# A change to a kernel

A Trainium2 kernel in raw Bass. Each change is traced through the code before it is run; then its result is given, and at the end why.

## The inputs

From the reference program:

~~~python
D_MODEL = 1024
BATCH = 1
SEQ = 256
DEPTH = 2
MEM_TOKENS = 256
GRID_W = 64
A_HEADS = 4
A_HEAD_DIM = D_MODEL // 8
A_WIDTH = A_HEADS * A_HEAD_DIM
A_CONV = 5
A_CHUNK = 128
B_HEADS = 8
B_HEAD_DIM = D_MODEL // 16
B_WIDTH = B_HEADS * B_HEAD_DIM
NA_ROWS = 8
NA_COLS = 16
C_HEADS = 8
C_HEAD_DIM = D_MODEL // 16
C_WIDTH = C_HEADS * 2 * C_HEAD_DIM
Q_BLOCK = 128
X_HEADS = 4
X_HEAD_DIM = D_MODEL // X_HEADS
FFN_HIDDEN = -(-8 * D_MODEL // (3 * 256)) * 256
ROPE_THETA = 10000.0
LN_EPS = 1e-5
DEEPNORM_ALPHA = (2 * DEPTH) ** 0.25
DEEPNORM_BETA = (8 * DEPTH) ** -0.25
N_EVEN = (DEPTH + 1) // 2
N_ODD = DEPTH // 2
EVEN_IN = 4 * A_WIDTH + 4 * A_HEADS + 3 * B_WIDTH
STATE_NEG = -1e30
CTX_LEN = 256
HEAD_DIM = 64
GROUP_W = D_MODEL // 4
N_HEADS = GROUP_W // HEAD_DIM
N_KV_HEADS = N_HEADS // 2
GQ = N_HEADS // N_KV_HEADS
KV_W = N_KV_HEADS * HEAD_DIM
IN_W = 5 * GROUP_W + 2 * (GROUP_W + 2 * KV_W)
SHORT_CONV = 3
CONF_CONV = 31
WINDOW = 128
N_EXPERTS = 16
EPS = 1e-6
def setup_inputs(seed=0):
    out = dict(first_inputs(seed))
    for name, value in second_inputs(seed + 1).items():
        if name != "x":
            out[name + "_2"] = value
    return out
def setup_inputs(seed=0):
    import zlib
    import numpy as np
    out = dict(_drawn_inputs(seed))
    spreads = {}
    factors = {'even_rpb': 8.0,
     'odd_lambda': 7.376,
     'odd_subln_g': 7.491,
     'ada_b_2': 3.68,
     'norm1_g_2': 8.0,
     'norm2_g_2': 45.183,
     'conv_b_b_2': 64.0,
     'conv_ln_g_2': 200.0,
     'conv_ln_b_2': 200.0,
     'sink_2': 8.0,
     'q_norm_g_2': 189.024,
     'k_norm_g_2': 64.0,
     'final_g_2': 200.0,
     'conv_b_w_2': 3.478}
    for name, (base, spread) in spreads.items():
        noise = np.random.default_rng([zlib.crc32(name.encode()), seed]).standard_normal(out[name].shape)
        drawn = base * np.exp(spread * noise) if base else spread * noise
        out[name] = __import__('jax').numpy.asarray(drawn.astype(out[name].dtype))
    for name, factor in factors.items():
        out[name] = (out[name] * factor).astype(out[name].dtype)
    return out
~~~

## The kernel

This version passes the check below. Parts that the changes do not touch are left out, as marked.

~~~python
import math
from contextlib import ExitStack
import numpy as np
import concourse.bass as bass
from concourse import mybir
F32 = mybir.dt.float32
F32R = mybir.dt.float32r
ALU = mybir.AluOpType
ACT = mybir.ActivationFunctionType
AX = mybir.AxisListType
P = 128
D = 1024
KC = D // P
SEQ = 256
T2 = SEQ // P
DEPTH = 2
A_HEADS, A_CONV = 4, 5
B_HEADS = 8
# ... lines 19 to 31 left out
NE = 16
# ... lines 33 to 63 left out
    def block(key, mat, n0, n1, kc=KC):
# ... lines 65 to 67 left out
    def matrix(key, mat, kc=KC):
# ... lines 69 to 87 left out
    for layer in range(DEPTH):
# ... lines 89 to 109 left out
    for layer in range(DEPTH):
# ... lines 111 to 144 left out
    def mark(self, kind, key, n=1):
        self.count[kind] = self.count.get(kind, 0) + n
        assert (kind, key) not in self.seen, (kind, key)
# ... lines 148 to 150 left out
def build(nc, w, out, table, stop=None):
# ... lines 152 to 158 left out
    for key, _ in units:
# ... lines 160 to 174 left out
    with ExitStack() as ctx:
# ... lines 176 to 190 left out
        xT, xT_r = both("xT", [P, KC, 2 * SEQ])
# ... lines 192 to 201 left out
        bank = [ctx.enter_context(nc.psum_tensor(f"bank{i}", [P, 512], F32)) for i in range(8)]
# ... lines 203 to 216 left out
        ident = con("ident")
# ... lines 218 to 255 left out
        xhat = area(8192, 4, D)
# ... lines 257 to 270 left out
        gain = sb("gain", [P, 2, KC, 2])
# ... lines 272 to 275 left out
        bias_e = sb("bias_e", [P, 2, NE])
        spread = area(6144, 4, KC, 16)
        shifted = area(6656, 2, KC, NE)
# ... lines 279 to 289 left out
        moe_pick, moe_pick_g = area(7680, 4, P), area(5120, 4, P)
        moe_silu = area(12800, 2, 512)
        def turned_rows(k):
            return xT[:, k % 4, :].rearrange("p (c k) -> p c k", c=4)
        def scalar_tiles(layer, kind, ts):
            return ts[:len(ts) // 2]
        def ctx_hat(t):
            return xT[:, 4 * (t - 2):4 * (t - 2) + 4, 0:SEQ]
        last_sum_banks = (6, 7, 0, 1, 2, 3, 4, 5)
        def sums_of(layer):
            return [(t + 2 * s, nb) for t in range(2) for nb in range(2) for s in range(2 if layer == 0 else 1)]
        def shift(layer, k):
            return mods_all[:, layer, 24 * k:24 * k + 8, :]
        LO, HI = 0, 1
        S = {k: sem(k) for k in EVENTS}
        MOE = ("pick", "xg_full", "xt", "g_full", "g_sb", "quarters", "silu", "hid", "ht_full", "ht_sb", "y_sb",
               "sum_full", "sum_free", "one", "one2", "loads")
        M = [{k: sem(f"moe{layer}_{k}") for k in MOE + (("rows_full", "rows_sb") if layer == 0 else ())} for layer in range(DEPTH)]
# ... lines 308 to 315 left out
        def signal(kind, key, n=1):
            marks.mark(kind, key, n)
            return S[kind], n
        def after(kind, key):
            return S[kind], marks.value(kind, key)
# ... lines 321 to 367 left out
        def full(key):
            b, n = fills[key]
            return bank_full[b], n
        def freed(key):
            return bank_free[fills[key][0]], 1
        def bank_of(key):
            return bank[fills[key][0]]
        block = ctx.enter_context(nc.Block())
        def unit(stage, i, q, k, scale, v, y, keys=256, bias=None, sink_at=None, size=512, parts=None):
# ... lines 377 to 379 left out
        na_units = [unit("na", h, [half(b_qkT, h // 2, h % 2)], [[half(b_qkT, 4 + h // 2, h % 2)]], 64 ** -0.5,
                         [b_v[:, kb, 64 * h:64 * h + 64] for kb in range(2)],
                         [(y1T[64 * (h % 2):64 * (h % 2) + 64, 4 + h // 2, :], 64 * (h % 2))],
                         bias=nab[:, :, h, :], parts=[tuple(v[64 * (h % 2):64 * (h % 2) + 64, 4 + h // 2] for v in (x_hi, y1_lo))]) for h in range(B_HEADS)]
# ... lines 384 to 424 left out
        def _(pe):
# ... lines 426 to 432 left out
            def dense_bank(key):
                dense[0] += 1
                return open_bank(key, dense[0] % 4)
# ... lines 436 to 446 left out
            def filled_now(key):
                b, n = fills[key]
                last_fill[0] = (bank_full[b], n)
                return bank_full[b], 1
# ... lines 451 to 470 left out
            def project_T_halves(key, src, width=512, new_bank=dense_bank, half_ready=None):
                out_banks = [new_bank(key + ("out", j)) for j in range(width // 256)]
                last_out[key] = key + ("out", len(out_banks) - 1)
                for h in range(2):
# ... lines 475 to 477 left out
                    for j, b in enumerate(out_banks):
# ... lines 479 to 485 left out
                        if h == 1:
                            mm.then_inc(*filled_now(key + ("out", j)))
# ... lines 488 to 492 left out
            def project_rows_halves(key, src, new_bank=dense_bank):
                out_banks = [new_bank(key + ("out", t)) for t in range(T2)]
                last_out[key] = key + ("out", T2 - 1)
                for h in range(2):
                    u, hi, lo = split_weights(key, h)
                    for t in range(T2):
# ... lines 499 to 503 left out
                        if h == 1:
                            mm.then_inc(*filled_now(key + ("out", t)))
# ... lines 506 to 510 left out
            def project_rows_tiles(key, src):
                out_banks = [open_bank(key + ("out", t), 4 + t) for t in range(T2)]
                last_out[key] = key + ("out", T2 - 1)
                for h in range(2):
                    u, hi, lo = split_weights(key, h)
                    for t in range(T2):
# ... lines 517 to 521 left out
                        if h == 1:
                            mm.then_inc(*filled_now(key + ("out", t)))
# ... lines 524 to 529 left out
            def rows_by_tile(keys, src, half_there, before_tile):
                parts = {}
                for t in range(T2):
                    for i, key in enumerate(keys):
# ... lines 534 to 546 left out
                        mm.then_inc(*filled_now(key + ("out", t)))
# ... lines 548 to 551 left out
            def project_rows(key, src, kc=KC, new_bank=dense_bank, ready=None, tile_ready=None):
# ... lines 553 to 572 left out
                for t in range(T2):
# ... lines 574 to 579 left out
                    mm.then_inc(*filled_now(key + ("out", t)))
# ... lines 581 to 612 left out
            def to_T(key, rows, tiles, new_bank=dense_bank):
                for t in tiles:
                    for h in range(2):
# ... lines 616 to 618 left out
                        mm.then_inc(*filled_now(key + (t, h)))
# ... lines 620 to 635 left out
            def turn(u):
                pe.wait_ge(*after("probs", u["key"]))
                pr = probs_of(u)
                for part in range(u["keys"] // 256):
# ... lines 640 to 645 left out
                    mm.then_inc(*filled_now(key))
# ... lines 647 to 673 left out
            pe.wait_ge(*after("xT", ("in", T2 - 1, 1)))
# ... lines 675 to 728 left out
            pe.wait_ge(*after("xT", ("mem", T2 - 1, 1)))
# ... lines 730 to 744 left out
            def norm_T(i, tiles=range(T2), two_banks=False):
                for t in tiles:
                    for h in range(2):
# ... lines 748 to 751 left out
                        mm.then_inc(*filled_now(("xT", i, t, h)))
            def ada_rows(l, g, h):
# ... lines 754 to 765 left out
                else:
                    mm.then_inc(*filled_now(key))
                for j in range(4):
                    last_reader[unit_at[key + (h, j)]] = last_fill[0] if h else (half_read, halves_read[0])
            def ada_T(l, g):
# ... lines 771 to 774 left out
                mm.then_inc(*filled_now(("modsT", l, g)))
            second_halves(("even_out",))
            for layer in range(DEPTH):
                if layer == 1:
# ... lines 779 to 781 left out
                    def half_there(t, h):
                        pe.wait_ge(*after("xT", (2, t, h)))
                    rows_by_tile([("odd_in", 4), ("odd_in", 5)], x_parts, half_there, tile_there)
                    for b in range(4):
                        project_T(("odd_in", b), x_parts)
                        for j in range(2):
# ... lines 788 to 790 left out
                            pe.matmul(r[:, :], con("rot32"), raw.rearrange("p a b -> p (a b)"), start=True, stop=True)\
                              .then_inc(*filled_now(("rot", i)))
                    pe.wait_ge(*after("rope_out", 7))
                    pe.wait_ge(*after("proj", ("odd_in", 5, "out", 1)))
                    def diff_scores(u):
                        for m in range(2):
# ... lines 797 to 801 left out
                            mm.then_inc(*filled_now(("s",) + u["key"] + (m,)))
                    def value_rows(u):
# ... lines 804 to 809 left out
                        mm.then_inc(*filled_now(("o",) + u["key"]))
                    def turn_o(t):
                        for g in range(2):
# ... lines 813 to 816 left out
                            mm.then_inc(*filled_now(("oT", g, t)))
# ... lines 818 to 841 left out
                def rows_turned(i):
                    return lambda h: pe.wait_ge(*after("xT", (i, T2 - 1, h)))
# ... lines 844 to 872 left out
                if layer == DEPTH - 1:
                    project_rows(("down", layer, 0), hid_T, FC, ready=hidden_ready)
                    for t in (2, 3):
                        pe.wait_ge(*after("xhat", (0, 0, t)))
                    for j in range(4):
# ... lines 878 to 882 left out
                        mm.then_inc(*filled_now(("hc", j)))
# ... lines 884 to 890 left out
            for layer in range(DEPTH):
# ... lines 892 to 894 left out
                def gate_rows_of(kind):
                    for s in range(seqs):
                        pe.wait_ge(*after("diag", (layer, kind, s)))
                        for h in range(2):
                            b = dense_bank(("gbc", layer, kind, s, h))
                            pe.matmul(b[:, :], con("ones"), (diag, diag_2)[s][:, 4 * h:4 * h + 4, :].rearrange("p a b -> p (a b)"),
                                      start=True, stop=True).then_inc(*filled_now(("gbc", layer, kind, s, h)))
                def gate_slots():
                    banks = [dense_bank(("gbc", layer, 1, h)) for h in range(2)]
                    for s in range(seqs):
                        pe.wait_ge(*after("diag", (layer, 1, s)))
                        for h in range(2):
                            mm = pe.matmul(banks[h][:, :], sel[:, s] if seqs == 2 else con("ones"),
                                           diag_2[:, 4 * h:4 * h + 4, :].rearrange("p a b -> p (a b)"), start=(s == 0), stop=(s == seqs - 1))
                            if s == seqs - 1:
                                mm.then_inc(*filled_now(("gbc", layer, 1, h)))
                        if s < seqs - 1:
                            mm.then_inc(*signal("diag_read", layer))
                            keep_busy(2)
                def chunk_half(name, b, wb, at, s, first):
                    for c in range(KC):
                        if not first and name == "bv0" and c % 2 == 0:
                            pe.wait_ge(*after("hT_odd" if c // 2 % 2 else "hT", (layer, 0, c // 2)))
# ... lines 918 to 957 stand in the diff
                    b = dense_bank(("c", layer, name))
                    for c in range(KC):
                        for v in range(2):
                            at = HD * (2 * v + j)
                            mm = pe.matmul(b[HD * v:HD * v + HD, 0:n_tok], wb(c)[:, at:at + HD], xT[:, c, 0:n_tok],
                                           start=(c == 0), stop=(c == KC - 1))
                    mm.then_inc(*filled_now(("c", layer, name)))
                def values2(name, wb, at):
                    b = dense_bank(("c", layer, name))
                    for t in range(4):
                        for c in range(KC):
                            mm = pe.matmul(b[:, P * t:P * t + P], xT[:, c, P * t:P * t + P], wb(c)[:, at:at + P],
                                           start=(c == 0), stop=(c == KC - 1))
                    mm.then_inc(*filled_now(("c", layer, name)))
                def square_sums2(names):
                    for name in names:
# ... lines 974 to 977 left out
                        pe.matmul(b[:, 0:n], con("blk64"), sq[:, i, 0:n], start=True, stop=True).then_inc(*filled_now(("qss", layer, name)))
                def rotations(names):
                    for name in names:
                        pe.wait_ge(*(after("proj", ("qk", layer, name)) if name[0] == "c" else after("rms", ("qk", layer, name))))
                        b = open_bank(("rot2", layer, name), ROT_BANK[name])
                        pe.matmul(b[:, 0:SEQ], con("rot16"), qk[:, QK_AT[name], 0:SEQ], start=True, stop=True)\
                          .then_inc(*filled_now(("rot2", layer, name)))
                def turn_conv():
                    for c in range(2):
                        pe.wait_ge(*after("uconv", (layer, c)))
                    for tp in range(seqs):
                        b = open_bank(("u", layer, tp), tp)
                        for t in range(2):
                            for c in range(2):
                                mm = pe.transpose(b[:, 256 * t + P * c:256 * t + P * c + P],
                                                  sig[:, c, (2 * tp + t) * P:(2 * tp + t + 1) * P], ident)
                        mm.then_inc(*filled_now(("u", layer, tp)))
# ... lines 995 to 1000 stand in the diff
                            square_sums2(("dq0", "dq1"))
                        chunk(blk + "k0", wb, 2 * P, 2 * SEQ)
                        values2(blk + "v", wb, 3 * P)
                        if blk == "c":
                            square_sums2(("dk0",))
                            rotations(("cq0", "cq1"))
                        if blk == "d":
                            gate_rows_of(0)
                            pe.wait_ge(*after("spread", layer))
                            b = dense_bank(("refold", layer))
# ... lines 1011 to 1014 left out
                            for s in range(seqs):
                                at = 4 * KC + NE * s
                                mm = pe.matmul(b[:, at:at + NE], con("ones"), shifted[:, s, 0, :], start=True, stop=True)
                            mm.then_inc(*filled_now(("refold", layer)))
                    elif blk == "ab":
# ... lines 1020 to 1025 left out
                        pe.wait_ge(*after("rope_out", ("qk", layer, "dk0")))
# ... lines 1027 to 1037 left out
                for c in range(2):
# ... lines 1039 to 1041 left out
                    mm.then_inc(*filled_now(("ub", layer, c)))
# ... lines 1043 to 1058 left out
                def turn_rows(k):
# ... lines 1060 to 1064 left out
                    mm.then_inc(*filled_now(("xr", layer, k)))
                def route(k):
# ... lines 1067 to 1071 left out
                    mm.then_inc(*(signal("routed", (layer, k)) if k < 2 * n_half - 1 else filled_now(("logits", layer))))
                for nb in range(2):
                    wb = w_block(("out2", layer, nb))
                    for t in tiles:
# ... lines 1076 to 1079 left out
                        mm.then_inc(*filled_now(("out2", layer, nb, "out", t)))
# ... lines 1081 to 1096 left out
                mm.then_inc(*filled_now(("affT", layer)))
# ... lines 1098 to 1103 left out
                mm.then_inc(*filled_now(("posT", layer)))
# ... lines 1105 to 1107 left out
                m, G, order = M[layer], experts_per_group(layer), moe_units(layer)
                U = len(order)
                n_sum = 2 * len(tiles)
# ... lines 1111 to 1150 left out
                def gather(i):
                    pe.wait_ge(m["pick"], i + 1)
                    pe.wait_ge(m["sum_free"], n_sum * i)
# ... lines 1154 to 1160 left out
                def gather_rows(i):
                    pe.wait_ge(m["pick"], i + 1)
                    pe.wait_ge(m["sum_free"], n_sum * i)
# ... lines 1164 to 1175 left out
                def scatter_part(i, part, last=False):
                    if part == 0:
                        pe.wait_ge(m["y_sb"], 2 * i + 2)
                    for n in range(part * n_sum // 4, (part + 1) * n_sum // 4):
                        if not last and part * n_sum >= 8 and n % seqs == 0:
                            pe.wait_ge(m["sum_free"], n_sum * i + n_sum + n + seqs - 2)
# ... lines 1182 to 1215 left out
                pe.wait_ge(m["g_sb"], NE // G)
# ... lines 1217 to 1219 left out
        def _(sp):
# ... lines 1221 to 1234 left out
            for key, view in units:
# ... lines 1236 to 1239 left out
                if key[0] == "experts":
                    layer = key[1]
                    m, G, order = M[layer], experts_per_group(layer), moe_units(layer)
# ... lines 1243 to 1251 left out
                    def read_through(n):
                        sp.wait_ge(m["quarters"], n)
                        sp.sem_inc(m["loads"], 1)
# ... lines 1255 to 1318 left out
        def _(pool):
# ... lines 1320 to 1379 left out
            for layer in range(DEPTH):
# ... lines 1381 to 1408 left out
                pool.sem_inc(*signal("short", layer))
# ... lines 1410 to 1414 left out
        def _(act):
# ... lines 1416 to 1445 left out
            def evac(key, dst, func=ACT.Copy):
# ... lines 1447 to 1455 left out
                act.sem_inc(*freed(key))
                if projected and key == last_out[block_key]:
                    follow(block_key)
            def done(kind, key):
                act.sem_inc(*signal(kind, key))
# ... lines 1461 to 1483 left out
            def exps(u, scale_in=True):
# ... lines 1485 to 1489 left out
                for t in range(2):
                    if u["bias"] is None:
# ... lines 1492 to 1494 left out
                        scale = u["scale"]
                    else:
                        src, scale = pr[:, t, :], 1.0
                    link(act.activation(pr[:, t, :], src, ACT.Exp, bias=small[:, m, t:t + 1], scale=scale,
                                        accum_out=small[:, m, 2 + t:3 + t]))
                    if u["bias"] is None and (parts == 2 or t == 1):
                        act.sem_inc(*freed(key))
# ... lines 1502 to 1538 left out
            act.activation(g_tmp, g_tmp, ACT.Exp, scale=-1.0).then_inc(*signal("gate_exp", 0))
# ... lines 1540 to 1550 left out
            act.sem_inc(*freed(("gate_cols",)))
# ... lines 1552 to 1593 left out
            for layer in range(DEPTH):
                if layer == 1:
# ... lines 1596 to 1598 left out
                    for t in range(T2):
                        for b in (4, 5):
# ... lines 1601 to 1603 left out
                            act.sem_inc(*freed(key))
# ... lines 1605 to 1619 left out
                    def diff_exps(u):
                        act.wait_ge(*after("nmax", u["key"]))
                        for m in range(2):
                            for t in range(2):
                                key = ("s",) + u["key"] + (m,)
                                link(act.activation(diff_probs(u, m)[:, t, :], bank_of(key)[:, 256 * t:256 * t + 256], ACT.Exp,
                                                    bias=small[:, u["n"] % 2, 2 * m + t:2 * m + t + 1], scale=u["scale"],
                                                    accum_out=small[:, u["n"] % 2, 4 + 2 * m + t:5 + 2 * m + t]))
                            act.sem_inc(*freed(key))
# ... lines 1629 to 1645 left out
                    for t in range(T2):
                        for g in range(2):
                            act.wait_ge(*full(("oT", g, t)))
                            act.activation(x_hi[:, 4 * g:4 * g + 4, P * t:P * t + P], bank_of(("oT", g, t))[:, :].rearrange("p (a b) -> p a b", a=4),
                                           ACT.Copy, scale=lam[:, 6:7]).then_inc(*signal("y_hi", (g, t)))
# ... lines 1651 to 1680 left out
                for k in range(FC // 2):
# ... lines 1682 to 1688 left out
                    act.sem_inc(*freed(key))
# ... lines 1690 to 1727 left out
            for layer in range(DEPTH):
# ... lines 1729 to 1742 left out
                def tile_root(key, t):
                    act.wait_ge(*after("mean_sq", ("rows", key, t)))
                    act.activation(std[:, t:t + 1], mv[:, t, 1:2], ACT.Sqrt).then_inc(*signal("rstd", ("tile", key, t)))
                def tile_squares(key, ts):
                    act.activation(small[:, 0, 15:16], con("ones")[:, 0:1], ACT.Sqrt)
# ... lines 1748 to 1776 stand in the diff
                        act.wait_ge(*full(key))
                        for c in (2 * j, 2 * j + 1):
                            ins = act.activation(xT[:, c, 0:SEQ], bank_of(key)[:, 256 * (c % 2):256 * (c % 2) + 256],
                                                 ACT.Identity, bias=shift(layer, 0)[:, c, 0:1], scale=gain[:, 0, c, 0:1])
                        link(ins)
                        act.sem_inc(*freed(key))
                        done("hT", (layer, 0, j))
# ... lines 1784 to 1786 left out
                for i in range(2):
# ... lines 1788 to 1790 left out
                    act.sem_inc(*freed(key))
# ... lines 1792 to 1798 left out
                        n, i = n_tok if name[1] == "q" else 2 * SEQ, int(name[2])
                        act.wait_ge(*(after("u_in2", (layer, i)) if name[1] == "q" else full(("qss", layer, f"dq{i}"))))
                        act.activation(sq[:, i, 0:n], qk[:, QK_AT[name], 0:n], ACT.Square).then_inc(*signal("sq", (layer, name)))
                def roots(names):
                    for name in names:
# ... lines 1804 to 1809 stand in the diff
                squares(("dq0", "dq1"))
                gate_rows()
                key = ("refold", layer)
                act.wait_ge(*full(key))
                for j in range(2):
# ... lines 1815 to 1817 left out
                link(act.activation(bias_e[:, 0:seqs, :].rearrange("p s e -> p (s e)"), bank_of(key)[:, at:at + NE * seqs], ACT.Copy))
                act.sem_inc(*freed(key))
# ... lines 1820 to 1822 left out
                squares(("dk0",))
# ... lines 1824 to 1828 left out
                roots(("dk0",))
# ... lines 1830 to 1832 left out
                def ah_evac(i):
# ... lines 1834 to 1837 left out
                    act.sem_inc(*freed(key))
                    done("ab_in", (layer, 4 + i))
                def conv_out():
                    act.wait_ge(*full(("ub", layer, 1)))
                    for c in range(2):
# ... lines 1843 to 1846 left out
                        act.sem_inc(*freed(key))
# ... lines 1848 to 1860 left out
                for k in range(2 * len(tiles)):
                    nb, t = divmod(k, len(tiles))
                    if nb and t < tiles[-1]:
                        act.wait_ge(*after("x2", (layer, 0, t)))
                        act.activation(xhat[:, t, :], x[:, t, :], ACT.Square, accum_out=mv[:, t, 0:1]).then_inc(*signal("ssq_act", (layer, 1, t)))
# ... lines 1866 to 1870 left out
                    act.sem_inc(*freed(key))
# ... lines 1872 to 1878 left out
                for t in tiles[-2:]:
                    act.wait_ge(*after("mean_sq", ("root", layer, t)))
                    act.activation(xhat[:, t, :].rearrange("k (c p) -> k c p", c=KC), x[:, t, :].rearrange("k (p c) -> k c p", c=KC),
                                   ACT.Identity, scale=rstd[:, t:t + 1]).then_inc(*signal("rows_hat", (layer, t)))
                gate_slots()
                m, G = M[layer], experts_per_group(layer)
# ... lines 1885 to 1888 left out
                def group(i, more=True):
# ... lines 1890 to 1893 left out
                    act.wait_ge(m["sum_free"], 2 * len(tiles) * i + 2 * len(tiles))
# ... lines 1895 to 1909 left out
            act.activation(x[:, 1, :], xhat[:, 3, :], ACT.Identity, scale=rstd[:, 1:2]).then_inc(*signal("xr", "final"))
        @block.vector
        def _(dve):
# ... lines 1913 to 1917 left out
            def done(kind, key):
                dve.sem_inc(*signal(kind, key))
            def drop(key):
                dve.sem_inc(*freed(key))
            def ada_T(l, g):
# ... lines 1923 to 1926 left out
                bias = cols[:, at:at + 16].rearrange("p (j q) -> p j q", j=4).unsqueeze(3).to_broadcast([P, 4, 4, 2])
# ... lines 1928 to 1941 left out
            def residual_norm(i, key, first_tile_T=False, by_tile=False):
# ... lines 1943 to 1950 left out
                for t in range(T2):
# ... lines 1952 to 1955 left out
                    dve.tensor_scalar(mv[:, t, 1:2], mv[:, t, 1:2], LN_EPS, None, ALU.add).then_inc(*signal("var", (i, t)))
# ... lines 1957 to 1991 left out
            def maxima(u):
# ... lines 1993 to 1996 left out
                for part in range(parts):
                    key = ("s",) + u["key"] + (part,)
                    dve.wait_ge(*full(key))
                    ts = slice(0, 2) if parts == 1 else slice(part, part + 1)
# ... lines 2001 to 2003 left out
                        link(dve.scalar_tensor_tensor(pr[:, ts, 0:n], src[:, :, 0:n], u["scale"], u["bias"][:, ts, :], ALU.mult, ALU.add))
                        if n < u["keys"]:
                            link(dve.tensor_scalar(pr[:, ts, n:], src[:, :, n:], u["scale"], None, ALU.mult))
# ... lines 2007 to 2009 left out
                scale = u["scale"] if u["bias"] is None else 1.0
                if u["sink"] is not None:
                    if scale != 1.0:
                        link(dve.tensor_scalar(small[:, m, 6:8], small[:, m, 6:8], scale, None, ALU.mult))
                        scale = 1.0
# ... lines 2015 to 2057 left out
            def gates():
                dve.wait_ge(*after("gate_b_in", 0))
                dve.wait_ge(*after("xT", ("mem", T2 - 1, 1)))
# ... lines 2061 to 2069 left out
                dve.tensor_scalar(g_tmp, g_tmp, 1.0, None, ALU.add).then_inc(*signal("gate_ln1", 0))
# ... lines 2071 to 2166 left out
            for layer in range(DEPTH):
                n0 = 3 * layer
                if layer == 1:
# ... lines 2170 to 2200 left out
                        link(dve.tensor_scalar(small[:, m, 0:4], small[:, m, 12:16], -u["scale"], None, ALU.mult))
# ... lines 2202 to 2229 left out
                    dve.tensor_scalar(o_var, o_ssq, 1.0 / P, LN_EPS, ALU.mult, ALU.add).then_inc(*signal("var", "diff"))
# ... lines 2231 to 2269 left out
                if layer == DEPTH - 1:
# ... lines 2271 to 2279 left out
                    dve.tensor_scalar(mv[:, 2:4, 1], mv[:, 2:4, 0], 1.0 / D, EPS, ALU.mult, ALU.add).then_inc(*signal("ssq2", "ctx"))
                    dve.wait_ge(*after("rstd", "ctx"))
                    link(dve.reciprocal(rstd[:, 2:4], std[:, 2:4]))
                    for t in (2, 3):
                        dve.tensor_scalar(ctx_hat(t), x[:, t, :].rearrange("p (c k) -> p c k", c=4), rstd[:, t:t + 1], None, ALU.mult)\
                           .then_inc(*signal("xhat", (0, 0, t)))
                    for j in range(4):
                        key = ("hc", j)
                        dve.wait_ge(*full(key))
                        for c in (2 * j, 2 * j + 1):
                            ins = dve.tensor_scalar(xT[:, c, SEQ:2 * SEQ], bank_of(key)[:, 256 * (c % 2):256 * (c % 2) + 256], gain[:, 0, c, 1:2],
                                                    shift(0, 0)[:, c, 1:2], ALU.mult, ALU.add)
                        link(ins)
                        drop(key)
                    done("hT_odd", "ctx")
                residual_norm(n0 + 2, ("down", layer), first_tile_T=(layer == 0))
                if layer == 0:
# ... lines 2297 to 2313 stand in the diff
                        ins = dve.scalar_tensor_tensor(xhat[:, t, :], x[:, t, :], 1.0, x[:, t, :], ALU.mult, ALU.mult,
                                                       accum_out=mv[:, t, 0:1])
                link(ins)
                dve.wait_ge(*after("ssq_act", (layer, kind)))
                dve.tensor_scalar(mv[:, 0:len(ts), 1], mv[:, 0:len(ts), 0], 1.0 / D, EPS, ALU.mult, ALU.add)\
                   .then_inc(*signal("ssq2", (layer, kind)))
                dve.wait_ge(*after("rstd", ("n2", layer, kind) if layer != "final" else "final"))
                link(dve.reciprocal(rstd[:, 0:len(ts)], std[:, 0:len(ts)]))
                if layer != "final":
                    for t in ts:
                        dve.tensor_scalar(xhat[:, t, :], x[:, t, :], rstd[:, t:t + 1], None, ALU.mult)\
                           .then_inc(*signal("xhat", (layer, kind, t)))
            dve.wait_ge(*after("x_ready", (5, 1)))
            dve.wait_ge(*after("sink_in", 0))
            for layer in range(DEPTH):
                seqs = 2 if layer == 0 else 1
                n_tok = SEQ * seqs
                tiles = range(2 * seqs)
# ... lines 2332 to 2338 stand in the diff
                        dve.wait_ge(*full(key))
                        for c in (2 * j, 2 * j + 1):
                            ins = dve.tensor_scalar(xT[:, c, 0:SEQ], bank_of(key)[:, 256 * (c % 2):256 * (c % 2) + 256], gain[:, 0, c, 0:1],
                                                    shift(layer, 0)[:, c, 0:1], ALU.mult, ALU.add)
                        link(ins)
                        drop(key)
                        done("hT_odd", (layer, 0, j))
# ... lines 2346 to 2348 left out
                link(dve.memset(u_pad[:, :, :, SEQ + PAD_B:SEQ + 2 * PAD_B], 0.0))
                done("zero", ("z", layer))
                for i in range(2):
                    dve.wait_ge(*after("u_in", (layer, "v", i)))
                    dve.wait_ge(*after("u_in", (layer, "g", i)))
# ... lines 2354 to 2359 stand in the diff
                    link(dve.tensor_scalar(y, u_pad[:, i, 0:seqs, 0:SEQ], col("conv_b", at), col("conv_bb", 2 * layer + i), ALU.mult, ALU.add))
                    for j in range(1, CONV_B):
                        link(dve.scalar_tensor_tensor(y, u_pad[:, i, 0:seqs, j:j + SEQ], col("conv_b", at + 2 * j), y, ALU.mult, ALU.add))
                    done("uconv", (layer, i))
                def rotate(names):
                    for name in names:
# ... lines 2366 to 2371 left out
                        link(dve.tensor_tensor(v, v, rtmp[:, 0, :], ALU.add))
                        done("rope_out", ("qk", layer, name))
                dve.wait_ge(*full(("gbc", layer, 0, seqs - 1, 1)))
                for names, others in ((("dq0", "dq1"), ("cq0", "cq1")), (("dk0",), ("ck0",))):
                    for i, name in enumerate(names):
# ... lines 2377 to 2379 left out
                        link(dve.tensor_scalar(qvar[:, i, 0:n], bank_of(key)[:, 0:n], 1.0 / HD, EPS, ALU.mult, ALU.add))
# ... lines 2381 to 2397 left out
                dve.tensor_scalar(mv[:, 0:len(tiles), 1], mv[:, 0:len(tiles), 1], EPS, None, ALU.add).then_inc(*signal("uvar", layer))
# ... lines 2399 to 2412 left out
                def root_of(t):
                    dve.tensor_scalar(mv[:, t, 1:2], mv[:, t, 0:1], 1.0 / D, EPS, ALU.mult, ALU.add).then_inc(*signal("mean_sq", (layer, t)))
# ... lines 2415 to 2417 left out
                def rows_hat(t):
                    dve.tensor_scalar(xhat[:, t, :].rearrange("k (c p) -> k c p", c=KC), x[:, t, :].rearrange("k (p c) -> k c p", c=KC),
                                      rstd[:, t:t + 1], None, ALU.mult).then_inc(*signal("xhat", (layer, 1, t)))
                L = len(tiles)
# ... lines 2422 to 2479 left out
                m, G = M[layer], experts_per_group(layer)
                n_sum = 2 * L
                dve.sem_inc(m["sum_free"], n_sum)
                def picks(i):
                    for s in range(seqs):
                        ts = slice(2 * s, 2 * s + 2)
# ... lines 2486 to 2513 left out
                def mean_of(t):
                    dve.wait_ge(*after("ssq_act", (next_key, 0, t)))
                    dve.tensor_scalar(mv[:, t, 1:2], mv[:, t, 0:1], 1.0 / D, EPS, ALU.mult, ALU.add).then_inc(*signal("mean_sq", ("rows", next_key, t)))
# ... lines 2517 to 2519 left out
                def scaled_rows(t):
                    root_in(t)
                    dve.tensor_scalar(xhat[:, t, :], x[:, t, :], rstd[:, t:t + 1], None, ALU.mult).then_inc(*signal("xhat", (1, 0, t)))
                def add_sum(i, n, bank_at):
                    t, nb = sums_of(layer)[n]
                    xs = x[:, t, 512 * nb:512 * nb + 512]
                    dve.wait_ge(m["sum_full"], n_sum * i + n + 1)
                    dve.tensor_tensor(xs, xs, bank[bank_at][:, :], ALU.add).then_inc(m["sum_free"], 1)
                def sums(i):
# ... lines 2529 to 2543 stand in the diff
                        mean_of(1)
                        root_in(0)
                        root_in(1)
                        done("mean_sq", "root")
# ... lines 2548 to 2560 stand in the diff
                        picks(i + 1)
                    if before:
                        sums(i - 1)
                    for nb in range(2):
                        dve.wait_ge(m["silu"], 2 * i + nb + 1)
# ... lines 2566 to 2576 left out
                with dve.Fori(1, NE // G - 1) as i:
                    group(i)
                group(NE // G - 1, more=False)
# ... lines 2580 to 2589 left out
        at, n = CONSTS[name]
# ... lines 2591 to 2660 left out
~~~

## The check

Each version is built for the chip and then run in the instruction-level simulator with its race detector on. The run must end, and the outputs must be finite and agree with the reference within bounds. A version can fail by a data race, a semaphore race, a deadlock, NaN or inf, wrong values, a read of memory that it has not written, or a refusal by the build. The simulator fills memory that was never written with NaN and refuses most reads of bytes that still belong to an earlier tile.

## Change 1, to the kernel above

~~~diff
--- before.py
+++ after.py
@@ -918,40 +918,37 @@
                         mm = pe.matmul(b[:, SEQ * s:SEQ * s + SEQ], wb(c)[:, at:at + P], xT[:, c, SEQ * s:SEQ * s + SEQ],
                                        start=(first and c == 0), stop=(not first and c == KC - 1))
                     return mm
+                def turn_hidden(s):
+                    for t in (2 * s, 2 * s + 1):
+                        pe.wait_ge(*after("xhat", (layer, 0, t)))
+                    for j in range(4):
+                        b = dense_bank(("h", layer, s, j))
+                        for c in (2 * j, 2 * j + 1):
+                            for t in range(T2):
+                                mm = pe.transpose(b[:, 256 * (c % 2) + P * t:256 * (c % 2) + P * t + P], xhat[:, 2 * s + t, P * c:P * c + P], ident)
+                        mm.then_inc(*filled_now(("h", layer, s, j)))
                 if layer == 0:
                     wb0 = w_block(("in2", layer, "b"))
                     early = [(name, at, open_bank(("c", layer, name), 4 + i)) for i, (name, at) in enumerate((k, v) for k, v in CHUNKS.items() if k[0] == "b")]
                     pe.wait_ge(*after("hT_odd", "ctx"))
                     for name, at, b in early:
                         chunk_half(name, b, wb0, at - IN2_BLOCKS[0][1], 1, True)
-                    for t in range(T2):
-                        pe.wait_ge(*after("xhat", (layer, 0, t)))
-                    for j in range(4):
-                        b = dense_bank(("h", layer, 0, j))
-                        for c in (2 * j, 2 * j + 1):
-                            for t in range(T2):
-                                mm = pe.transpose(b[:, 256 * (c % 2) + P * t:256 * (c % 2) + P * t + P], xhat[:, t, P * c:P * c + P], ident)
-                        mm.then_inc(*filled_now(("h", layer, 0, j)))
+                    turn_hidden(0)
                     for name, at, b in early:
                         chunk_half(name, b, wb0, at - IN2_BLOCKS[0][1], 0, False)\
                             .then_inc(bank_full[fills[("c", layer, name)][0]], 1)
                         last_fill[0] = full(("c", layer, name))
                 else:
-                    for t in range(4):
-                        pe.wait_ge(*after("xhat", (layer, 0, t)))
-                    for c in range(KC):
-                        b = dense_bank(("h", layer, 0, c))
-                        for t in range(4):
-                            mm = pe.transpose(b[:, P * t:P * t + P], xhat[:, t, P * c:P * c + P], ident)
-                        mm.then_inc(*filled_now(("h", layer, 0, c)))
-                def chunk_there(c):
-                    pe.wait_ge(*after("hT_odd" if c % 2 else "hT", (layer, 0, c)))
+                    turn_hidden(0)
+                def chunk_there(c, s):
+                    if c % 2 == 0:
+                        pe.wait_ge(*after("hT_odd" if c // 2 % 2 else "hT", (layer, s, c // 2)))
                 def chunk(name, wb, at, n=n_tok):
                     key = ("c", layer, name)
                     b = open_bank(key, LATE_BANK[name]) if name in LATE_BANK else dense_bank(key)
                     for c in range(KC):
-                        if layer and name == "bv0":
-                            chunk_there(c)
+                        if layer and name in ("bv0", "dk0"):
+                            chunk_there(c, 1 if name == "dk0" else 0)
                         mm = pe.matmul(b[:, 0:n], wb(c)[:, at:at + P], xT[:, c, 0:n], start=(c == 0), stop=(c == KC - 1))
                     mm.then_inc(*filled_now(("c", layer, name)))
                 def queries(name, wb, j):
@@ -995,6 +992,8 @@
                 for blk, n0, n1 in IN2_BLOCKS:
                     wb = wb0 if (layer, blk) == (0, "b") else w_block(("in2", layer, blk))
                     if blk in "dc":
+                        if layer and blk == "d":
+                            turn_hidden(1)
                         for i in range(2):
                             queries(f"{blk}q{i}", wb, i)
                         if blk == "c":
@@ -1748,29 +1747,30 @@
                     for k, t in enumerate(ts):
                         act.wait_ge(*after("x2", (0 if key == 1 else DEPTH - 1, 1, t)))
                         act.activation(xhat[:, t, :], x[:, t, :], ACT.Square, accum_out=mv[:, t, 0:1]).then_inc(*signal("ssq_act", (key, 0, t)))
-                        if k:
+                        if k % 2:
                             tile_root(key, ts[k - 1])
-                    tile_root(key, ts[-1])
+                            tile_root(key, t)
                 def norm_rows(kind, ts):
                     squares_of(layer, kind, ts)
                     act.wait_ge(*after("ssq2", (layer, kind)))
                     act.activation(std[:, 0:len(ts)], mv[:, 0:len(ts), 1], ACT.Sqrt).then_inc(*signal("rstd", ("n2", layer, kind)))
-                def hidden_T(kind, ns):
-                    for c in range(0, KC, 2):
-                        act.wait_ge(*full(("h", layer, kind, c)))
-                        for s in range(ns):
-                            ins = act.activation(xT[:, c, SEQ * s:SEQ * s + SEQ], bank_of(("h", layer, kind, c))[:, SEQ * s:SEQ * s + SEQ],
-                                                 ACT.Identity, bias=shift(layer, kind)[:, c, s:s + 1], scale=gain[:, kind, c, s:s + 1])
+                def hidden_T(s):
+                    for j in (0, 2):
+                        key = ("h", layer, s, j)
+                        act.wait_ge(*full(key))
+                        for c in (2 * j, 2 * j + 1):
+                            ins = act.activation(xT[:, c, SEQ * s:SEQ * s + SEQ], bank_of(key)[:, 256 * (c % 2):256 * (c % 2) + 256],
+                                                 ACT.Identity, bias=shift(layer, 0)[:, c, s:s + 1], scale=gain[:, 0, c, s:s + 1])
                         link(ins)
-                        act.sem_inc(*freed(("h", layer, kind, c)))
-                        done("hT", (layer, kind, c))
+                        act.sem_inc(*freed(key))
+                        done("hT", (layer, s, j))
                 if layer:
-                    tile_squares(layer, [t for t, nb in sums_of(0) if nb])
+                    tile_squares(layer, list(range(4)))
                 else:
                     norm_rows(0, range(T2))
                 act.wait_ge(*after("mods", layer))
                 if layer:
-                    hidden_T(0, 2)
+                    hidden_T(0)
                 else:
                     for j in (0, 2):
                         key = ("h", layer, 0, j)
@@ -1804,6 +1804,8 @@
                         n, i = n_tok if name[1] == "q" else 2 * SEQ, int(name[2])
                         act.wait_ge(*after("ssq", ("qk", layer, name)))
                         act.activation(qvar[:, i, 0:n], qvar[:, i, 0:n], ACT.Sqrt).then_inc(*signal("rstd", ("qk", layer, name)))
+                if layer:
+                    hidden_T(1)
                 for name in ("dq0", "dq1", "dk0"):
                     qk_evac(name)
                 evac(("c", layer, "dv"), v2[:, :, 1, :])
@@ -2297,17 +2299,16 @@
                     norm_T(n0 + 2, [1])
             if stop:
                 return
-            def hidden_T(layer, kind, ns):
-                for c in range(1, KC, 2):
-                    key = ("h", layer, kind, c)
+            def hidden_T(layer, s):
+                for j in (1, 3):
+                    key = ("h", layer, s, j)
                     dve.wait_ge(*full(key))
-                    for s in range(ns):
-                        span = slice(SEQ * s, SEQ * s + SEQ)
-                        ins = dve.tensor_scalar(xT[:, c, span], bank_of(key)[:, span], gain[:, kind, c, s:s + 1],
-                                                shift(layer, kind)[:, c, s:s + 1], ALU.mult, ALU.add)
+                    for c in (2 * j, 2 * j + 1):
+                        ins = dve.tensor_scalar(xT[:, c, SEQ * s:SEQ * s + SEQ], bank_of(key)[:, 256 * (c % 2):256 * (c % 2) + 256],
+                                                gain[:, 0, c, s:s + 1], shift(layer, 0)[:, c, s:s + 1], ALU.mult, ALU.add)
                     link(ins)
                     drop(key)
-                    done("hT_odd", (layer, kind, c))
+                    done("hT_odd", (layer, s, j))
             def norm_rows(layer, kind, ts):
                 for t in ts:
                     if t not in scalar_tiles(layer, kind, ts):
@@ -2332,7 +2333,7 @@
                 if not layer:
                     norm_rows(layer, 0, range(T2))
                 if layer:
-                    hidden_T(layer, 0, 2)
+                    hidden_T(layer, 0)
                 else:
                     for j in (1, 3):
                         key = ("h", layer, 0, j)
@@ -2354,6 +2355,8 @@
                     a, b = (v[:, i, 0:n_tok].rearrange("p (s k) -> p s k", k=SEQ) for v in (sig, sq))
                     link(dve.tensor_tensor(u_pad[:, i, 0:seqs, PAD_B:PAD_B + SEQ], a, b, ALU.mult))
                     done("u_in2", (layer, i))
+                if layer:
+                    hidden_T(layer, 1)
                 for i in range(2):
                     y = sig[:, i, 0:n_tok].rearrange("p (s k) -> p s k", k=SEQ)
                     at = 62 * layer + i
@@ -2529,15 +2532,16 @@
                     for n in range(n_sum):
                         add_sum(i, n, 6 + n % 2)
                 def last_sums():
-                    i, ready = NE // G - 1, []
-                    for n, (t, nb) in enumerate(sums_of(layer)):
-                        add_sum(i, n, last_sum_banks[n])
+                    i, added, at = NE // G - 1, [0], {s: n for n, s in enumerate(sums_of(layer))}
+                    def add_half(t, nb):
+                        add_sum(i, at[t, nb], last_sum_banks[at[t, nb]])
+                        added[0] += 1
                         if nb:
-                            dve.wait_ge(m["sum_free"], n_sum * (i + 1) + n + 1)
+                            dve.wait_ge(m["sum_free"], n_sum * (i + 1) + added[0])
                             done("x2", (layer, 1, t))
-                            ready.append(t)
-                        if n == 5:
-                            mean_of(ready[0])
+                    for t in range(T2):
+                        for nb in range(2):
+                            add_half(t, nb)
                     if layer:
                         mean_of(0)
                         link(dve.tensor_tensor(xhat[:, 3, :], x[:, 1, :], final_row, ALU.mult))
@@ -2548,13 +2552,18 @@
                         dve.scalar_tensor_tensor(x[:, 0, :], x[:, 0, :], rstd[:, 0:1], final_row, ALU.mult, ALU.mult)\
                            .then_inc(*signal("x_ready", ("final", 0)))
                     else:
-                        mean_of(ready[1])
-                        scaled_rows(ready[0])
-                        mean_of(ready[2])
-                        scaled_rows(ready[1])
-                        mean_of(ready[3])
-                        scaled_rows(ready[2])
-                        scaled_rows(ready[3])
+                        mean_of(0)
+                        add_half(2, 0)
+                        mean_of(1)
+                        scaled_rows(0)
+                        scaled_rows(1)
+                        add_half(2, 1)
+                        for nb in range(2):
+                            add_half(3, nb)
+                        mean_of(2)
+                        mean_of(3)
+                        scaled_rows(2)
+                        scaled_rows(3)
                 def group(i, before=True, more=True):
                     dve.wait_ge(m["g_full"], i + 1)
                     if more:
~~~

### Trace

1. The hunks, in order.
   - PE: new `turn_hidden(s)` waits for two `xhat` tiles and transposes them into four dense banks, keys `("h", layer, s, j)`. Layer 0 calls it for s=0. Layer 1's four-tile loop, with its wait on all four `xhat` marks, becomes `turn_hidden(0)`. `chunk_there` gets an `s`, and `dk0` now waits for s=1.
   - PE: layer 1 calls `turn_hidden(1)` at the start of block "d".
   - ACT: `tile_squares` takes the roots in pairs over tiles 0 to 3. `hidden_T(s)` evacuates j = 0, 2.
   - ACT: `hidden_T(1)` stands before the d evacuations.
   - DVE: `hidden_T(layer, s)` evacuates j = 1, 3. The first call is changed to match, and a second follows the `u_in2` products.
   - DVE: `last_sums` adds by tile instead of by n, touching `sum_full`, `sum_free`, `x2`, `mv`, `xhat` and PSUM sum banks.

2. Keys and shapes of `turn_hidden`. For s=1, j=3 the chunks are c=6,7, the rows are `xhat[:, 2:4]`, and the columns are 0..511 of one bank. The evacuations write `xT[:, c, 256:512]` from `bank[:, 256*(c%2):+256]`, which matches. ACT takes j=0,2 under `hT` and DVE takes j=1,3 under `hT_odd`. `chunk_there` for c=0,2,4,6 selects j=0,1,2,3 with the same parity split. The keys agree.

3. Is any second-half `xT` column read too early? In layer 1 n_tok is 256, so the b chunks and `queries` read columns 0:256 only. `dk0` is the first reader of 2*SEQ columns in block d, and it waits per pair; `dv` follows on the same PE queue. This closes on `if layer and name in ("bv0", "dk0")`.

4. Does the ACT/DVE pairing loop for ever? ACT in layer 1 squares t=0, then t=1, then takes roots 0 and 1, then does t=2, t=3 and their roots. DVE does `mean_of(0)`, which needs square 0, then `add_half(2, 0)`, `mean_of(1)`, which needs square 1, then `scaled_rows(0)`, which needs root 0. Both `mean_sq` marks 0 and 1 exist before any root is awaited. ACT's square of t=2 needs `x2` (0,1,2), issued after `add_half(2, 1)`, which depends on nothing from ACT beyond roots 0 and 1. No cycle appears here. The printed order of `hidden_T(1)` also has PE waiting only for tiles that DVE finishes before its first `hidden_T`.

5. Counts in `last_sums`. `sums_of(0)` gives n: 0=(0,0), 1=(2,0), 2=(0,1), 3=(2,1), 4=(1,0), 5=(3,0), 6=(1,1), 7=(3,1). With n_sum=8, `add_sum` for (0,1) waits `sum_full` >= 8i+3, for (1,1) >= 8i+7, and (2,0) then needs only 8i+2, already met. `sum_free` is bumped once per addition, and `added` is 2, 4, 6, 8 at the nb=1 waits, so 8(i+1)+added is the exact count. For layer 1 the order (0,0),(0,1),(1,0),(1,1) equals the n order, so nothing changes there.

6. Banks of those sums. `last_sum_banks = (6, 7, 0, 1, 2, 3, 4, 5)`. Hence (0,0) is in bank 6, (0,1) in 0, (1,0) in 2, (1,1) in 4, (2,0) in 7, (2,1) in 1, (3,0) in 3, (3,1) in 5. All eight are filled by PE, and each stays live until DVE's `tensor_tensor(xs, xs, bank[bank_at][:, :], ALU.add)` has read it.

7. Who keeps PE off banks 1 and 3 until then? `add_sum` increments `m["sum_free"]`, not `bank_free`; `dense_bank` returns `open_bank(key, dense[0] % 4)`, whose bookkeeping is by `fills` and `freed(key)`. The sums have no such key in the printed code. In the old code the closing line was `for t in range(4): pe.wait_ge(*after("xhat", (layer, 0, t)))` before the first dense bank of layer 1. The last `xhat` mark came after all eight additions on DVE, so that wait covered every sum bank.

8. The new order by hand, DVE in layer 0's tail: add bank 6, add bank 0 (`x2` 0), add bank 2, add bank 4 (`x2` 1), `mean_of(0)`, add bank 7, `mean_of(1)`, `scaled_rows(0)`, `scaled_rows(1)`, then `add_half(2, 1)` reading bank 1, then (3,0) reading bank 3, then (3,1) reading bank 5. The marks `xhat` (1,0,0) and (1,0,1) fire before banks 1, 3 and 5 are read.

9. PE in layer 1: `turn_hidden(0)` waits for exactly those two marks. It then opens four consecutive dense banks; whatever `dense[0]` holds, four consecutive values modulo 4 cover banks 0, 1, 2 and 3. The transposes of one j write all 512 columns of bank 1, and of another j all of bank 3. No printed line between orders them after DVE's reads of (2,1) and (3,0).

10. Could something else order them? The `xhat` waits are fulfilled by DVE instructions older than those reads, so they order nothing later. `pe.wait_ge(m["g_sb"], NE // G)` precedes the last scatter. The bodies of `open_bank` and lines 892 to 894 and 1217 to 1219 are left out; nothing printed there waits on `sum_free` for the last group, and the printed scatter wait is skipped by `not last`.

11. The consequence. The Trainium skill page on PSUM says engines must be kept apart by semaphore per bank and quadrant, and that a TensorE write against a VectorE access of the same bank collides without any hardware arbitration. Here PE's transpose into bank 1 can overlap or precede the addition of tile 2's second half, and likewise tile 3's first half in bank 3. An early transpose would also replace the sum, giving wrong `x` for the context rows.

12. Remaining places. `xhat[:, 2:4]` is written by ACT squares and then by DVE `scaled_rows(2)` and `(3)`, while PE reads only tiles 0 and 1 in `turn_hidden(0)`; the second call waits for tiles 2 and 3. The new operands are the old forms with other slices, each legal for ACT and DVE reading PSUM. No further fault shows.

13. Weighing. The unordered PE write against DVE's sum reads in banks 1 and 3 exists on every schedule, because no wait links them, and the race detector should meet it before any output is compared. Wrong values are second. The left-out bodies are the only room for a pass. The forecast is a data race on the PSUM sum banks at the start of layer 1.

Verdict before the run: it fails with a data race (chance of passing: 13 in 100).

### Result

The version failed with a data race.

~~~text
PsumBankConflict: PSUM bank conflict (core 0): PE WRITE(bank1) and the earlier DVE READ(bank1) both use PSUM bank 1, partitions 0-31, and nothing orders them: the earlier instruction is DVE instruction #1114 and engine PE is only synchronized with DVE instructions through #1113.
Prior Instruction I-17060 : DVE TensorTensor wait:S[moe0_sum_full]>=60 out=[dt.float32@x_set+2560:[[4096, 128], [1, 512]]] in=[dt.float32@x_set+2560:[[4096, 128], [1, 512]], dt.float32@bank1_set:[[512, 128], [1, 512]]] op=AluOpType.add  update:S[moe0_sum_free]++1
Current Instruction I-8575 :  PE Matmult wait:S[bank_free1]>=51 out=[dt.float32@bank1_set:[[512, 128], [1, 128]]] in=[dt.float32@const_set:[[3808, 128], [1, 128]], dt.float32@arena_set+8960:[[16384, 128], [1, 128]]] start_tensor_calc=True stop_tensor_calc=True is_transpose=True tile_size=(128, 128) tile_position=(0, 0) 
~~~

## Trying a fix

Steps 7 to 9 found this. DVE #1114 reads `bank1` after `moe0_sum_full` >= 60, or 8*7+3+1, the (2,1) sum; PE's `bank_free1` >= 51 and synchronization through #1113 do not cover it. PE needs the last addition's mark, `x2` (0,1,3), covering banks 1, 3 and 5.

~~~diff
--- before.py
+++ after.py
@@ -940,4 +940,5 @@
                         last_fill[0] = full(("c", layer, name))
                 else:
+                    pe.wait_ge(*after("x2", (0, 1, 3)))
                     turn_hidden(0)
                 def chunk_there(c, s):
~~~

DVE marks `x2` (0,1,3) after `sum_free` reaches 64+8 = 72, so every sum bank has been read before PE's first transpose. Nothing on that path needs PE's later work, so no cycle appears. PE still starts without the scaled rows of tiles 2 and 3. The main risk is that the late `turn_hidden(1)` reads `xhat` rows whose arena bytes block b already reuses, through unprinted layout lines; a pass remains more likely. Chance of passing: 70 in 100.

The patched version passed the check.

The run confirms that the wait on `x2` (0,1,3) removes the conflict and closes no cycle; the patched version was not run on a chip. The patch cures the fault but orders more than those transposes need. Six additions, `sum_free` >= 70, release bank 1, and the seventh, `sum_free` >= 71, releases bank 3; banks 0 and 2 are released before the first `xhat` mark. The eighth addition releases bank 5, whose next PE use in layer 1 is not in the printed lines. It gives up overlapping the transposes of tiles 0 and 1 with the last additions. The forecast's reuse of `xhat` bytes was a guess at left-out lines.

## Why change 1 failed

The Trainium skill's PSUM page gives the rule: accesses to one bank and quadrant by two engines must be ordered. Before the change all eight additions preceded even the first `xhat` mark, so PE's wait on those marks covered every sum bank. The change moves the additions (2,1), (3,0) and (3,1) after the marks of tiles 0 and 1, and lets PE start on those two marks.

A chip would not be safe either: that page says the hardware does not arbitrate, and that accesses which meet raise `PSUM_COLLISION`, with the colliding reads mostly returning wrong data.

The trace in hindsight. The forecast was right. Steps 6 to 9 decided it, and they hold: the bank map, the release through `sum_free` alone, and four consecutive dense banks behind two `xhat` marks. The bank 3 conflict with (3,0) follows from the same order but is not named by the message. Step 6's filling of all eight banks and step 10 rest partly on left-out lines; the message settles step 10's doubt for bank 1. The patched version waits for all eight additions, so the second exposed bank is also covered.

To carry over. When a change lets a consumer start after half of the tiles, check which PSUM banks the unfinished half still occupies: a wait that covered all tiles may have been the only order between one engine's late accesses and another engine's next accesses to those banks.
